# A change to a kernel

A Trainium2 kernel in raw Bass. Each change is traced through the code before it is run; then its result is given, and at the end why.

## The inputs

From the reference program:

~~~python
D_MODEL = 1024
BATCH = 1
SEQ = 256
DEPTH = 2
CTX_LEN = 256
GRID_W = 64
EPS = 1e-6
N_MOD = 6
HEAD_DIM = 64
ATTN_WIDTH = D_MODEL // 2
N_HEADS = ATTN_WIDTH // HEAD_DIM
N_KV_HEADS = 2
Q_PER_KV = N_HEADS // N_KV_HEADS
ROPE_THETA = 10000.0
ATTN_BLOCK = 128
SSD_WIDTH = D_MODEL - ATTN_WIDTH
SSD_HEAD_DIM = 64
SSD_HEADS = SSD_WIDTH // SSD_HEAD_DIM
SSD_GROUPS = 2
HEADS_PER_GROUP = SSD_HEADS // SSD_GROUPS
D_STATE = 128
CONV_WIDTH = 5
SSD_CHUNK = 128
D_FF = -(-8 * D_MODEL // (3 * 256)) * 256
Q_DIM = N_HEADS * HEAD_DIM
KV_DIM = N_KV_HEADS * HEAD_DIM
BC_DIM = SSD_GROUPS * D_STATE
XBC_DIM = SSD_WIDTH + 2 * BC_DIM
IN_DIM = Q_DIM + 2 * KV_DIM + SSD_WIDTH + XBC_DIM + SSD_HEADS
IN_SPLITS = (Q_DIM, Q_DIM + KV_DIM, Q_DIM + 2 * KV_DIM, Q_DIM + 2 * KV_DIM + SSD_WIDTH,
             Q_DIM + 2 * KV_DIM + SSD_WIDTH + XBC_DIM)
N_HEADS_2 = D_MODEL // HEAD_DIM
N_KV_HEADS_2 = 4
GROUP = N_HEADS_2 // N_KV_HEADS_2
RMS_EPS = 1e-6
NEG_INF = -1e30
def setup_inputs(seed=0):
    out = dict(first_inputs(seed))
    for name, value in second_inputs(seed + 1).items():
        if name != "x":
            out[name + "_2"] = value
    return out
def setup_inputs(seed=0):
    import zlib
    import numpy as np
    out = dict(_drawn_inputs(seed))
    spreads = {}
    factors = {'q_norm': 8.0,
     'k_norm': 8.0,
     'conv_b': 3.399,
     'd_skip': 2.742,
     'attn_gain_2': 3.714,
     'b_ada_2': 3.697,
     'kv_gain_2': 8.0,
     'b_kv_ada_2': 8.0,
     'cmp_pe_k_2': 5.642}
    for name, (base, spread) in spreads.items():
        noise = np.random.default_rng([zlib.crc32(name.encode()), seed]).standard_normal(out[name].shape)
        drawn = base * np.exp(spread * noise) if base else spread * noise
        out[name] = jnp.asarray(drawn.astype(out[name].dtype))
    for name, factor in factors.items():
        out[name] = (out[name] * factor).astype(out[name].dtype)
    return out
~~~

## The kernel

This version passes the check below. Parts that the changes do not touch are left out, as marked.

~~~python
import math
import numpy as np
import concourse.bass as bass
from concourse import mybir
F32 = mybir.dt.float32
I32 = mybir.dt.int32
U32 = mybir.dt.uint32
ALU = mybir.AluOpType
ACT = mybir.ActivationFunctionType
AX = mybir.AxisListType.X
P = 128
D = 1024
KD = D // P
# ... lines 14 to 18 left out
HD = 64
LAT, CTX = 0, 1
# ... lines 21 to 25 left out
FCOL = 256
# ... lines 27 to 31 left out
class Engine:
    def __init__(self, nc, engine, name):
        self.e, self.sem, self.n, self.met = engine, nc.alloc_semaphore(name), 0, {}
    def now(self):
        return (self.sem, self.n)
    def wait(self, *marks):
        for sem, value in marks:
            if value > self.met.get(sem.name, 0):
                self.e.wait_ge(sem, value)
                self.met[sem.name] = value
    def op(self, f, *a, after=(), **k):
        self.wait(*after, self.now())
        return self.free(f, *a, **k)
    def free(self, f, *a, **k):
        f(*a, **k).then_inc(self.sem, 1)
        self.n += 1
        return self.now()
class Slot:
    def __init__(self, nc, name, ap):
        self.ap, self.sem, self.n, self.reader = ap, nc.alloc_semaphore(name), 0, None
# ... lines 52 to 54 left out
def constants():
    p = np.arange(P)
    tri = (p[:, None] <= p[None, :]).astype(np.float32)
# ... lines 58 to 75 left out
    sel = np.zeros((2, 2, P), np.float32)
    sel[0, 0], sel[1, 1] = 1.0, 1.0
    c["sel"] = sel
    return c
def build(nc, i, out):
    sp = Engine(nc, nc.sync, "s_sp")
# ... lines 82 to 96 stand in the diff
    arena = sb("arena", [P, 11904])
    work = sb("work", [P, 3072])
    w_slots = [Slot(nc, f"s_w{s}", sb(f"wslot{s}", [P, 4096])) for s in range(2)]
    d_slots = [Slot(nc, f"s_d{s}", sb(f"dslot{s}", [P, 2048])) for s in range(2)]
    ring = {"w": 0, "d": 0}
    psum = nc.alloc_psum_tensor("psum", [P, 8, 512], F32)
    bank_free = [[] for _ in range(8)]
    const = {}
    s_par = nc.alloc_semaphore("s_par")
    par = [0]
    def param(dst, src):
        nc.scalar.dma_start(dst, src).then_inc(s_par, 16)
        par[0] += 16
    for name, arr in constants().items():
        flat = arr.reshape(arr.shape[0], -1)
        buf = sb("c_" + name, list(flat.shape))
        param(buf[:], nc.inline_tensor(flat, name="k_" + name).ap())
        const[name] = buf
    ident, ones = const["ident"], const["ones"]
    tri = const["tri"][:].rearrange("p (d i) -> p d i", d=2)
# ... lines 117 to 120 left out
    sel = const["sel"][:].rearrange("p (s q) -> p s q", s=2)
    ccol = sb("ccol", [P, 3, KD])
    cs = sb("cs", [P, KD, 4])
    gcol = sb("gcol", [P, 9, KD])
    for n, name in enumerate(["c", "c_ctx", "c_2"]):
        src = i[name] if name == "c_ctx" else i[name][0]
        param(ccol[:, n, :], src.rearrange("(p k) -> p k", k=KD))
    gains = [("norm_mix_pre", 0), ("norm_mix_pre", 1), ("norm_ffn_pre", 0), ("norm_ffn_pre", 1),
             ("attn_gain_2", 0), ("attn_gain_2", 1), ("ffn_gain_2", 0), ("ffn_gain_2", 1), ("kv_gain_2", None)]
    for n, (name, l) in enumerate(gains):
        src = i[name] if l is None else i[name][l]
        param(gcol[:, n, :], src.rearrange("(p k) -> p k", k=KD))
    qkn = sb("qkn", [P, 2, 2, HD])
    dtp = sb("dtp", [P, 2, 3, 2, 8])
    ssdn = sb("ssdn", [P, 512])
    for l in range(2):
        param(qkn[:, l, 0, :], i["q_norm"][l].partition_broadcast(P))
        param(qkn[:, l, 1, :], i["k_norm"][l].partition_broadcast(P))
        for d, way in enumerate(("fwd", "bwd")):
# ... lines 140 to 148 stand in the diff
    wr = sb("wr", [P, KD, NEXP])
    param(wr[:], i["moe_w_router_2"][0].rearrange("(p k) e -> p k e", k=KD))
    w2 = sb("w2", [P, 2, 2, HD])
    pe16 = sb("pe16", [16, 2, P])
    for n, kv in enumerate("kv"):
        param(w2[:, n], i[f"cmp_w2_{kv}_2"].rearrange("(c p) d -> p c d", p=P))
        param(pe16[:, n, :], i[f"cmp_pe_{kv}_2"].rearrange("(c a) d -> c (a d)", a=2))
    for s, name in ((LAT, "x"), (CTX, "ctx")):
        param(x[:, s], i[name][0].rearrange("(t p) d -> p t d", p=P))
    convp = sb("convp", [P, 2, KD, 6])
    col = sb("col", [P, 2, 3, 2, KD])
    st = sb("st", [P, 64])
    rope2 = sb("rope2", [P, NT, 2, HD])
    params = (s_par, par[0])
    s_row = nc.alloc_semaphore("s_row")
    rows = [0]
    def meet():
        marks = [e.now() for e in (pe, ve, ac)]
        for e in (pe, ve, ac):
            e.wait(*marks)
    def bank_for_pe(b):
        pe.wait(*bank_free[b])
        return psum[:, b, :]
    def read_by(b, *marks):
        bank_free[b] = list(marks)
    def load_rows(*pairs):
        ac.wait(ve.now(), ac.now())
        for dst, src in pairs:
            nc.scalar.dma_start(dst, src).then_inc(s_row, 16)
            rows[0] += 16
# ... lines 179 to 185 left out
        bk = bank_for_pe(l)
# ... lines 187 to 191 left out
    bk = bank_for_pe(2)
# ... lines 193 to 220 left out
    def w_slot():
        s = w_slots[ring["w"] % 2]
        ring["w"] += 1
        return s
    def fetch(slot, *pairs):
        if slot.reader:
            sp.wait(slot.reader)
        for dst, src in pairs:
# ... lines 229 to 301 stand in the diff
        ac.op(a.activation, dst, m_, ACT.Sqrt, after=[ve.now()])
        ve.op(v.reciprocal, dst, dst, after=[ac.now()])
        ve.op(v.tensor_tensor, m_, m_, dst, ALU.mult)
        ve.op(v.tensor_tensor, m_, m_, dst, ALU.mult)
        ve.op(v.tensor_scalar, m_, m_, -0.5, 1.5, ALU.mult, ALU.add)
        ve.op(v.tensor_tensor, dst, dst, m_, ALU.mult)
    def normed_T(s, which):
        for tt in range(NT):
            ss = st[:, tt:tt + 1]
            ac.op(a.activation, xn[:], x[:, s, tt, :], ACT.Square, accum_out=ss, after=[ve.now(), pe.now()])
            rstd(ss, D, 1)
            ac.op(a.activation, xn[:], x[:, s, tt, :], ACT.Copy, scale=ss, after=[ve.now()])
            for half in range(2):
                bk = bank_for_pe(half)
# ... lines 316 to 325 left out
        for tt in range(NT):
# ... lines 327 to 335 left out
    def product(w, c0, c1, sink, banks):
        wv = w.rearrange("(p k) n -> p k n", k=KD)
        nb = 0
        for c in range(c0, c1, 512):
            n = min(512, c1 - c)
            slot = w_slot()
            tile = slot.ap[:, 0:KD * n].rearrange("p (k n) -> p k n", k=KD)
            pe.wait(fetch(slot, (tile, wv[:, :, c:c + n])))
            pe.wait(ve.now())
            for tt in range(NT):
                b = banks[nb % len(banks)]
                nb += 1
                bk = bank_for_pe(b)
                for k in range(KD):
                    mm = t.matmul(bk[:, 0:n], XT[:, k, tt * P:(tt + 1) * P], tile[:, k, :],
                                  start=(k == 0), stop=(k == KD - 1))
                mm.then_inc(pe.sem, 1)
                pe.n += 1
                sink(tt, c, n, b)
            slot.reader = pe.now()
    def keep_in(buf):
        def sink(tt, c, n, b):
            if tt == 0:
                ac.op(a.activation, buf[:, tt, c:c + n], psum[:, b, 0:n], ACT.Copy, after=[pe.now()])
                read_by(b, ac.now())
            else:
# ... lines 362 to 395 stand in the diff
    def acc_tile(tt):
        return psum[:, 2 * tt:2 * tt + 2, :].rearrange("p b n -> p (b n)")
    names = ["gu", "silu", "h", "tr", "ev", "dn"]
    fs = {n: nc.alloc_semaphore("s_f" + n) for n in names}
    fn = dict.fromkeys(names, 0)
    sg = work[:, 0:512].rearrange("p (t n) -> p t n", t=NT)
    hb = work[:, 512:1024].rearrange("p (t n) -> p t n", t=NT)
    hT = work[:, 1024:2048].rearrange("p (a k q) -> p a k q", a=2, k=2)
    moe_y = cat[:]
    def hold(engine, sem, value):
# ... lines 406 to 411 stand in the diff
                sp.wait(s.reader)
        return ws, ds
    def close_slots(ws, ds, total):
        ring["w"] += total
        ring["d"] += total
        for u in range(2):
            steps_u = (total + 1 - u) // 2
            ws[u].n += 32 * steps_u
            ds[u].n += 16 * steps_u
            ws[u].reader = (fs["gu"], fn["gu"])
            ds[u].reader = (fs["dn"], fn["dn"])
    def ffn(steps, gate_up, down):
        meet()
        base = dict(fn)
        ws, ds = open_slots()
        wn, dn_ = [s.n for s in ws], [s.n for s in ds]
        def value(name, per, i_, plus):
            return i_ * per + (base[name] + plus)
        def landed(n0, per, u, i_):
            return (i_ - u) * (per // 2) + (n0[u] + per)
        def load(i_, u):
            hold(nc.sync, fs["gu"], value("gu", 2, i_, -2))
            tile = ws[u].ap[:].rearrange("p (k c n) -> p k c n", k=KD, c=2)
            for c in range(2):
                nc.sync.dma_start(tile[:, :, c, :], gate_up(c, i_)).then_inc(ws[u].sem, 16)
            hold(nc.sync, fs["dn"], value("dn", 1, i_, -1))
            nc.sync.dma_start(ds[u].ap[:].rearrange("p (k n) -> p k n", k=2), down(i_)).then_inc(ds[u].sem, 16)
        def up(i_, u, tt):
            hold(t, ws[u].sem, landed(wn, 32, u, i_))
            hold(t, fs["h"], value("h", 2, i_, tt - 1))
            for k in range(KD):
                mm = t.matmul(psum[:, 4 + tt, :], XT[:, k, tt * P:(tt + 1) * P],
                              ws[u].ap[:, k * 512:(k + 1) * 512], start=(k == 0), stop=(k == KD - 1))
            mm.then_inc(fs["gu"], 1)
            hold(a, fs["gu"], value("gu", 2, i_, tt + 1))
            hold(a, fs["h"], value("h", 2, i_, tt - 1))
            a.activation(sg[:, tt, :], psum[:, 4 + tt, 0:FCOL], ACT.Silu).then_inc(fs["silu"], 1)
        def hidden(i_, tt):
            hold(v, fs["silu"], value("silu", 2, i_, tt + 1))
            hold(v, fs["tr"], value("tr", 2, i_, tt - 1))
            v.tensor_tensor(hb[:, tt, :], sg[:, tt, :], psum[:, 4 + tt, FCOL:512], ALU.mult).then_inc(fs["h"], 1)
        def turn(i_, u, tt):
            hold(t, fs["h"], value("h", 2, i_, tt + 1))
            hold(t, fs["ev"], value("ev", 2, i_, tt - 1))
            for k in range(2):
                mm = t.transpose(psum[:, 6 + tt, k * P:(k + 1) * P], hb[:, tt, k:FCOL:2], ident[:])
            mm.then_inc(fs["tr"], 1)
            hold(v, fs["tr"], value("tr", 2, i_, tt + 1))
            hold(v, fs["dn"], value("dn", 1, i_, -1))
            v.tensor_copy(hT[:, u, :, tt * P:(tt + 1) * P],
                          psum[:, 6 + tt, 0:256].rearrange("p (k q) -> p k q", k=2)).then_inc(fs["ev"], 1)
        def downs(i_, u, start, stop):
            hold(t, ds[u].sem, landed(dn_, 16, u, i_))
            hold(t, fs["ev"], value("ev", 2, i_, 2))
            for tt in range(NT):
                for k in range(2):
                    for h in range(2):
                        mm = t.matmul(psum[:, 2 * tt + h, :], hT[:, u, k, tt * P:(tt + 1) * P],
                                      ds[u].ap[:, k * D + h * 512:k * D + (h + 1) * 512],
                                      start=start and k == 0, stop=stop and k == 1)
            mm.then_inc(fs["dn"], 1)
        def step(i_, u):
            load(i_, u)
            up(i_, u, 0)
            if not isinstance(i_, int) or i_ > 0:
                turn(i_ - 1, 1 - u, 1)
            hidden(i_, 0)
            up(i_, u, 1)
            hidden(i_, 1)
            turn(i_, u, 0)
# ... lines 482 to 525 left out
    PT = work[:, 1536:2560].rearrange("p (a n) -> p a n", a=2)
    msum = st[:, 16:40]
    def attention(heads, per_kv, qT, kT, keys, vals, bias, finish):
# ... lines 529 to 533 left out
        def scores(u):
# ... lines 535 to 543 left out
            free = [turned[u - 3]] if u >= 3 else []
# ... lines 545 to 566 left out
        def values(u):
# ... lines 568 to 572 left out
            for b in range(nk // P):
                mm = t.matmul(o[:, (h % 8) * HD:(h % 8 + 1) * HD], PT[:, par_, b * P:(b + 1) * P],
                              vals(h // per_kv, b), start=(b == 0), stop=(b == nk // P - 1))
            mm.then_inc(pe.sem, 1)
# ... lines 577 to 613 left out
    dtB = work[:, 1024:2048].rearrange("p (h q) -> p h q", h=8)
    def ssd(l, s, with_y):
        meet()
        ve.op(v.memset, xbcT[:, :, 0:2], 0.0)
        ve.op(v.memset, xbcT[:, :, 258:260], 0.0)
        for b2 in range(0, 8, 2):
            b = (b2 // 2) % 2
            bk = bank_for_pe(b)
            for n in range(4):
                blk, tt = b2 + n // 2, n % 2
                pe.free(t.transpose, bk[:, n * P:(n + 1) * P], proj[:, tt, XBC0 + blk * P:XBC0 + (blk + 1) * P], ident[:])
# ... lines 625 to 647 stand in the diff
        ve.op(v.tensor_scalar, e_, xx, -1.0, None, ALU.mult)
        ve.op(v.tensor_tensor, e_, e_, xx, ALU.min)
        ac.op(a.activation, e_, e_, ACT.Exp, after=[ve.now()])
        ve.op(v.tensor_scalar, u_, e_, 1.0, None, ALU.add, after=[ac.now()])
        ac.op(a.activation, ln, u_, ACT.Ln, after=[ve.now()])
        ve.op(v.tensor_scalar, u_, u_, 1.0, None, ALU.subtract, after=[ac.now()])
        ve.op(v.tensor_scalar, m_, u_, 0.0, None, ALU.is_equal)
        ve.op(v.tensor_tensor, ln, ln, m_, ALU.add)
        ve.op(v.tensor_tensor, ln, ln, e_, ALU.mult)
        ve.op(v.tensor_tensor, u_, u_, m_, ALU.add)
        ve.op(v.reciprocal, u_, u_)
        ve.op(v.tensor_tensor, ln, ln, u_, ALU.mult)
        ve.op(v.tensor_scalar, xx, xx, 0.0, None, ALU.max)
        ve.op(v.tensor_tensor, dt, xx, ln, ALU.add)
# ... lines 662 to 680 stand in the diff
                pe.free(t.matmul, bk[:, 8:16], ones[:], dA, start=True, stop=True)
                acum, tot, dte, ea, cd = (ex[:, 8 * j:8 * j + 8] for j in range(5))
                ve.op(v.tensor_copy, ex[:, 0:16], bk[:, 0:16], after=[pe.now(), ac.now()])
                read_by(0, ve.now())
# ... lines 685 to 688 left out
                xh = xtok[:, tt, :].rearrange("p (h f) -> p h f", f=HD)
                ve.op(v.tensor_tensor, xdt.rearrange("p (h f) -> p h f", f=HD), xh, bc(dtc, 2, HD), ALU.mult)
                ve.op(v.tensor_tensor, xde.rearrange("p (h f) -> p h f", f=HD), xdt.rearrange("p (h f) -> p h f", f=HD),
# ... lines 692 to 705 stand in the diff
                        ve.op(v.tensor_tensor, dec[:, 4 * g:4 * g + 4, :], dec[:, 4 * g:4 * g + 4, :],
                              bc(smat[:, tt, g, :], 1, 4), ALU.mult, after=[ac.now()])
                    o = bank_for_pe(4)
                    pe.wait(ve.now())
                    for h in range(8):
                        pe.free(t.matmul, o[:, h * HD:(h + 1) * HD], dec[:, h, :], xdt[:, h * HD:(h + 1) * HD],
# ... lines 712 to 715 left out
                    else:
                        ve.op(v.tensor_tensor, y, y, o, ALU.add, after=[pe.now()])
                    read_by(4, ve.now())
                    if not fresh:
                        o = bank_for_pe(5)
# ... lines 721 to 741 left out
        if with_y:
            for tt in range(NT):
# ... lines 744 to 749 left out
                ss = st[:, tt:tt + 1]
# ... lines 751 to 753 left out
    def mixer_in(l, s):
        normed_T(s, 0)
        product(i["w_in"][l], 0, IN1, keep_in(proj), [0, 1, 2, 3])
        for tt in range(NT):
# ... lines 758 to 761 left out
            ss = st[:, 0:10]
# ... lines 763 to 770 left out
            heads_T(proj[:, tt, 512:640], tt, 2, kT, 0 if s == CTX else T)
            if s == CTX:
                ve.op(v.tensor_copy, vctx[:, tt, :], proj[:, tt, V0:V0 + 128], after=[ac.now(), pe.now()])
    def mixer(l, s, with_out):
        mixer_in(l, s)
        if with_out:
            nkeys = T if s == CTX else 2 * T
# ... lines 778 to 780 left out
                return proj[:, b - NT, V0 + g * HD:V0 + (g + 1) * HD]
            attention(8, 4, qT, kT, lambda tt: nkeys, vals, None, into_cat)
        ssd(l, s, with_out)
        if with_out:
# ... lines 785 to 791 stand in the diff
        for s in (CTX, LAT):
            mixer(l, s, s == LAT or l == 0)
        for s in ((CTX, LAT) if l == 0 else (LAT,)):
# ... lines 795 to 801 stand in the diff
    keep = off[0]
    kT2 = cut(1024).rearrange("p (g q) -> p g q", g=4)
    iqT = cut(2304).rearrange("p (h q) -> p h q", h=9)
# ... lines 805 to 809 left out
    normed_T(LAT, 0)
    product(i["a_w_in_2"][0], 0, IN2, keep_in(proj2), [0, 1, 2, 3])
    for tt in range(NT):
# ... lines 813 to 820 left out
    for tt in range(NT):
        nk = keys2(tt)
        sc = score[:, tt, 0:nk]
        for h in range(8):
            u = h % 2
            bk = bank_for_pe(u)
            pe.wait(ac.now())
            pe.free(t.matmul, bk[:, 0:nk], iqT[0:HD, h, tt * P:(tt + 1) * P], iqT[0:HD, 8, 0:nk], start=True, stop=True)
            ac.op(a.activation, rel[:, u, 0:nk], bk[:, 0:nk], ACT.Relu, after=[pe.now(), ve.now()])
            read_by(u, ac.now())
            wi = proj2[:, tt, IW0 + h:IW0 + h + 1]
            if h == 0:
                ve.op(v.tensor_scalar, sc, rel[:, u, 0:nk], wi, None, ALU.mult, after=[ac.now()])
            else:
# ... lines 835 to 840 stand in the diff
        ve.op(v.tensor_scalar, sc, left[:, 0:nk], TAKEN / 2, NEG, ALU.is_gt, ALU.mult)
        ve.op(v.tensor_tensor, sc, sc, causal[:, tt, 0:nk], ALU.add)
    meet()
# ... lines 844 to 857 stand in the diff
    ksT = cut(1024).rearrange("p (g q) -> p g q", g=4)
    kwT = cut(1024).rearrange("p (g q) -> p g q", g=4)
    dup = cut(512).rearrange("p (h a f) -> p h a f", h=4, a=2)
# ... lines 861 to 870 left out
    normed_T(LAT, 2)
    product(i["w_kv_2"], 0, 1536, keep_in(kv), [0, 1, 2, 3])
    for tt in range(NT):
# ... lines 874 to 878 left out
    for n in range(2):
        for tt in range(NT):
# ... lines 881 to 894 left out
        slot = w_slot()
        tile = slot.ap[:].rearrange("p (c n) -> p c n", c=16)
        pe.wait(fetch(slot, (tile, i["cmp_w1_%s_2" % "kv"[n]].rearrange("(c p) n -> p c n", p=P))))
        bk = bank_for_pe(3)
# ... lines 899 to 902 left out
        slot.reader = pe.now()
        ac.op(a.activation, hid[0:60], bk[0:60, 0:256], ACT.Gelu_apprx_tanh, after=[pe.now()])
        read_by(3, ac.now())
        bk = bank_for_pe(2)
# ... lines 907 to 911 left out
        bk = bank_for_pe(3)
# ... lines 913 to 926 left out
    for tt in range(NT):
# ... lines 928 to 930 left out
    ve.op(v.tensor_scalar, gcf, gcf, 1.0, None, ALU.add, after=[ac.now()])
    ve.op(v.reciprocal, gcf, gcf)
    for tt in range(NT):
        bk = bank_for_pe(0)
# ... lines 935 to 939 left out
        ve.op(v.tensor_scalar, pc, s3, 0.125, None, ALU.mult, after=[pe.now()])
# ... lines 941 to 944 left out
        ac.op(a.activation, pc, pc, ACT.Exp, after=[ve.now()])
# ... lines 946 to 949 left out
        for h0 in range(0, 16, 4):
# ... lines 951 to 959 left out
            for h in range(4):
                c0 = ((h0 + h) % 8) * HD
                pe.free(t.matmul, o[:, c0:c0 + HD], pcT[0:NCMP, u, h, :], vc[0:NCMP, h0 // 4, :], start=True, stop=True)
            if h0 % 8 == 4:
                ve.wait(pe.now())
                into_cat(tt, h0 - 4, o.rearrange("p (h f) -> p h f", f=HD), cmx[:, 16 + h0 - 4:16 + h0 + 4])
                read_by(4 + h0 // 8, ve.now())
    def add_branch(branch):
        def finish(tt, h0, o, inv):
            ve.op(v.tensor_tensor, inv, inv, gcf[:, tt, 3 * h0 + branch:3 * h0 + branch + 22:3], ALU.mult)
            th = tmp[:, 0:512].rearrange("p (h f) -> p h f", f=HD)
            ve.op(v.tensor_tensor, th, o, bc(inv, 2, HD), ALU.mult)
            dst = cat[:, tt, h0 * HD:(h0 + 8) * HD]
            ve.op(v.tensor_tensor, dst, dst, tmp[:, 0:512], ALU.add)
        return finish
    for branch, kTb, v0 in ((1, ksT, 768), (2, kwT, 1280)):
# ... lines 976 to 982 stand in the diff
    utok = cut(2 * D).rearrange("p (t n) -> p t n", t=NT)
    XTe = cut(D).rearrange("p (k q) -> p k q", k=KD)
    onehot = cut(256).rearrange("p (t q) -> p t q", t=NT)
    gated = cut(256).rearrange("p (t q) -> p t q", t=NT)
    scat = cut(256).rearrange("p (t q) -> p t q", t=NT)
    yexp = cut(D)
# ... lines 989 to 991 left out
    top, topf, one, cnt = (cut(8) for _ in range(4))
    topi, full = sb("topi", [P, 8], U32), sb("full", [P, 1], I32)
    ve.op(v.memset, gate, 0.0)
    ve.op(v.memset, slot_of, -1.0)
    ve.op(v.memset, moe_y, 0.0)
    iota8, iotas = const["iota"][:, 0:8], const["iota"][:]
    for tt in range(NT):
        bk = bank_for_pe(4)
# ... lines 1000 to 1019 left out
    bk = bank_for_pe(4)
# ... lines 1021 to 1033 left out
    for tt in range(NT):
        for half in range(2):
# ... lines 1036 to 1043 left out
    for n in ("onehot", "xsum", "xte", "gated", "scat_t", "scat", "yexp", "back", "ysum"):
        fs[n] = nc.alloc_semaphore("s_m" + n)
        nc.gpsimd.sem_inc(fs[n], 1)
        fn[n] = 1
    s_start = nc.alloc_semaphore("s_start")
# ... lines 1049 to 1052 left out
    def moe(c):
        base = dict(fn)
        ws, ds = open_slots()
# ... lines 1056 to 1058 left out
        def run(e):
# ... lines 1060 to 1063 left out
            def landed(n0, per, u, i_):
                return (e * steps + i_) * (per // 2) + (n0[u] + per - u * (per // 2))
            def load(i_, u):
                nc.sync.wait_ge(fs["gu"], at("gu", i_, -1))
                tile = ws[u].ap[:].rearrange("p (k c n) -> p k c n", k=KD, c=2)
                for g in range(2):
                    src = gv[g][:, bass.ds(e, 1), :, bass.ds(i_ * FCOL, FCOL)].rearrange("p e k n -> p (e k) n")
                    nc.sync.dma_start(tile[:, :, g, :], src).then_inc(ws[u].sem, 16)
            def load_down(i_, u):
                nc.sync.wait_ge(fs["dn"], at("dn", i_, -1))
                nc.sync.dma_start(ds[u].ap[:].rearrange("p (k n) -> p k n", k=2),
                                  dv[:, bass.ds(e * steps + i_, 1)].rearrange("p i k n -> p (i k) n")).then_inc(ds[u].sem, 16)
            def up(i_, u):
                t.wait_ge(ws[u].sem, landed(wn, 32, u, i_))
# ... lines 1078 to 1080 left out
                for k in range(KD):
                    mm = t.matmul(psum[:, 2 + u, :], XTe[:, k, :], ws[u].ap[:, k * 512:(k + 1) * 512],
                                  start=(k == 0), stop=(k == KD - 1))
                mm.then_inc(fs["gu"], 1)
                a.wait_ge(fs["gu"], at("gu", i_, 1))
                a.wait_ge(fs["h"], at("h", i_, -1))
                a.activation(sg1[:, u, :], psum[:, 2 + u, 0:FCOL], ACT.Silu).then_inc(fs["silu"], 1)
            def hidden(i_, u):
                v.wait_ge(fs["silu"], at("silu", i_, 1))
                v.wait_ge(fs["tr"], at("tr", i_, -1))
                v.tensor_tensor(hb1[:, u, :], sg1[:, u, :], psum[:, 2 + u, FCOL:512], ALU.mult).then_inc(fs["h"], 1)
            def turn(i_, u):
                t.wait_ge(fs["h"], at("h", i_, 1))
                t.wait_ge(fs["ev"], at("ev", i_, -1))
                for k in range(2):
                    mm = t.transpose(psum[:, 4 + u, k * P:(k + 1) * P], hb1[:, u, k:FCOL:2], ident[:])
                mm.then_inc(fs["tr"], 1)
                v.wait_ge(fs["tr"], at("tr", i_, 1))
                v.wait_ge(fs["dn"], at("dn", i_, -1))
                v.tensor_copy(hT1[:, u], psum[:, 4 + u, 0:256].rearrange("p (k q) -> p k q", k=2)).then_inc(fs["ev"], 1)
            def downs(i_, u, start=False, stop=False):
                t.wait_ge(ds[u].sem, landed(dn_, 16, u, i_))
# ... lines 1103 to 1105 left out
                for k in range(2):
                    for h in range(2):
                        mm = t.matmul(psum[:, h, :], hT1[:, u, k, :], ds[u].ap[:, k * D + h * 512:k * D + (h + 1) * 512],
                                      start=start and k == 0, stop=stop and k == 1)
                mm.then_inc(fs["dn"], 1)
            def step(i_, u):
                load(i_, u)
                up(i_, u)
                if not isinstance(i_, int) or i_ > 0:
                    load_down(i_ - 1, 1 - u)
                    turn(i_ - 1, 1 - u)
                hidden(i_, u)
                if not isinstance(i_, int) or i_ > 1:
                    downs(i_ - 2, u, start=isinstance(i_, int) and i_ == 2)
# ... lines 1120 to 1135 left out
            for tt in range(NT):
                mm = t.transpose(psum[:, 6, tt * P:(tt + 1) * P], gated[:, tt, :], ident[:])
            mm.then_inc(fs["scat_t"], 1)
            v.wait_ge(fs["scat_t"], of("scat_t", 1, 1))
            v.wait_ge(fs["back"], of("back", 4, 0))
            v.tensor_copy(scat, psum[:, 6, 0:256].rearrange("p (t q) -> p t q", t=NT)).then_inc(fs["scat"], 1)
# ... lines 1142 to 1144 left out
            for h in range(2):
                a.activation(yexp[:, h * 512:(h + 1) * 512], psum[:, h, :], ACT.Copy).then_inc(fs["yexp"], 1)
            t.wait_ge(fs["scat"], of("scat", 1, 1))
            for q in range(4):
# ... lines 1149 to 1157 left out
                v.tensor_tensor(y, y, psum[:, 6 + tt, :], ALU.add).then_inc(fs["ysum"], 1)
        def gather(e, of):
# ... lines 1160 to 1165 left out
            for half in range(2):
                for k in range(4):
                    kk_ = 4 * half + k
                    for tt in range(NT):
                        mm = t.matmul(psum[:, 6 + half, k * P:(k + 1) * P], utok[:, tt, kk_ * P:(kk_ + 1) * P],
                                      onehot[:, tt, :], start=(tt == 0), stop=(tt == NT - 1))
                mm.then_inc(fs["xsum"], 1)
                a.wait_ge(fs["xsum"], of("xsum", 2, 3 + half))
# ... lines 1174 to 1176 left out
        with nc.Fori(0, NEXP) as e:
# ... lines 1178 to 1184 left out
        close_slots(ws, ds, total)
        for e_ in (nc.tensor, nc.vector, nc.scalar):
            e_.wait_ge(fs["ysum"], fn["ysum"])
            e_.wait_ge(fs["xte"], fn["xte"])
    moe(0)
    for e_ in (nc.tensor, nc.vector, nc.scalar, nc.sync, nc.gpsimd):
        e_.wait_ge(ve.sem, ve.n)
# ... lines 1192 to 1198 stand in the diff
        ss = st[:, tt:tt + 1]
        ac.op(a.activation, xn[:], x[:, LAT, tt, :], ACT.Square, accum_out=ss, after=[ve.now()])
        rstd(ss, D, 1)
        ve.op(v.scalar_tensor_tensor, cat[:, tt, :], x[:, LAT, tt, :], ss, prow[:, 0, :], ALU.mult, ALU.mult,
              after=[(s_row, rows[0])])
        nc.sync.wait_ge(ve.sem, ve.n)
        nc.sync.dma_start(ov[:, tt, :], cat[:, tt, :]).then_inc(s_out, 16)
    nc.sync.wait_ge(s_out, 16 * NT)
NAMES = ["x", "c", "ctx", "c_ctx", "w_mod", "b_mod", "norm_mix_pre", "norm_mix_post", "norm_ffn_pre",
         "norm_ffn_post", "w_in", "q_norm", "k_norm", "conv_w", "conv_b", "dt_bias_fwd", "dt_bias_bwd",
         "a_log_fwd", "a_log_bwd", "d_skip", "ssd_norm", "w_out", "w_gate", "w_up", "w_down", "c_2",
         "positions_2", "attn_gain_2", "ffn_gain_2", "w_ada_2", "b_ada_2", "a_w_in_2", "a_w_out_2",
         "b_w_q_2", "b_w_out_2", "kv_gain_2", "w_kv_ada_2", "b_kv_ada_2", "w_kv_2", "cmp_pe_k_2",
# ... lines 1212 to 1229 left out
~~~

## The check

Each version is built for the chip and then run in the instruction-level simulator with its race detector on. The run must end, and the outputs must be finite and agree with the reference within bounds. A version can fail by a data race, a semaphore race, a deadlock, NaN or inf, wrong values, a read of memory that it has not written, or a refusal by the build. The simulator fills memory that was never written with NaN and refuses most reads of bytes that still belong to an earlier tile.

## Change 1, to the kernel above

~~~diff
--- before.py
+++ after.py
@@ -82,15 +82,16 @@
     pe = Engine(nc, nc.tensor, "s_pe")
     ve = Engine(nc, nc.vector, "s_ve")
     ac = Engine(nc, nc.scalar, "s_ac")
+    po = Engine(nc, nc.gpsimd, "s_po")
     v, a, t = nc.vector, nc.scalar, nc.tensor
     def sb(name, shape, dt=F32):
         return nc.alloc_sbuf_tensor(name, shape, dt)
     x = sb("x", [P, 2, NT, D])
-    wide = sb("wide", [P, 6 * D])
+    wide = sb("wide", [P, 5216])
     XT = sb("XT", [P, KD, T])
     cat = sb("cat", [P, NT, D])
-    gates = sb("gates", [2, 2, D])
-    grow = sb("grow", [P, D])
+    stage = sb("stage", [2, 2, 512])
+    grow = sb("grow", [P, 2, D])
     prow = sb("prow", [P, 2, D])
     xn = sb("xn", [P, D])
     tmp = sb("tmp", [P, D])
@@ -140,9 +141,9 @@
             param(dtp[:, l, 0, d, :], i["dt_bias_" + way][l].partition_broadcast(P))
             param(dtp[:, l, 1, d, :], i["a_log_" + way][l].partition_broadcast(P))
         param(dtp[:, l, 2, 0, :], i["d_skip"][l].partition_broadcast(P))
-        stage = (xn, tmp)[l]
-        param(stage[0:5, :], i["conv_w"][l])
-        param(stage[5:6, :], i["conv_b"][l:l + 1])
+        taps = (xn, tmp)[l]
+        param(taps[0:5, :], i["conv_w"][l])
+        param(taps[5:6, :], i["conv_b"][l:l + 1])
     posi = sb("posi", [P, NT], I32)
     with nc.allow_non_contiguous_dma(reason="256 positions"):
         param(posi[:], i["positions_2"][0].rearrange("(t p) -> p t", p=P))
@@ -229,73 +230,119 @@
             nc.sync.dma_start(dst, src).then_inc(slot.sem, 16)
             slot.n += 16
         return (slot.sem, slot.n)
-    s_mod = nc.alloc_semaphore("s_mod")
-    s_modv = nc.alloc_semaphore("s_modv")
-    mods = [0]
-    def modulation(w, b, tiles, first, m_rows):
-        modrow = wide[0:m_rows, 0:tiles * 512]
-        meet()
-        load_rows((modrow, b.partition_broadcast(m_rows)))
-        ve.wait((s_row, rows[0]))
-        wv = w.rearrange("(p k) n -> p k n", k=KD)
-        base = mods[0]
-        slots = [w_slot(), w_slot()]
-        def step(j, u, r):
-            slot = slots[u]
-            if r is None:
-                if slot.reader:
-                    sp.wait(slot.reader)
-                landed = slot.n + 16
-            else:
-                nc.sync.wait_ge(s_mod, j + (base - 1))
-                landed = r * 16 + (slot.n + 16)
-            nc.sync.dma_start(slot.ap[:].rearrange("p (k n) -> p k n", k=KD),
-                              wv[:, :, bass.ds(j * 512, 512)]).then_inc(slot.sem, 16)
-            t.wait_ge(slot.sem, landed)
-            if r is not None:
-                t.wait_ge(s_modv, j + (base - 1))
-            for k in range(KD):
-                mm = t.matmul(psum[0:m_rows, 6 + u, :], cs[:, k, first:first + m_rows],
-                              slot.ap[:, k * 512:(k + 1) * 512], start=(k == 0), stop=(k == KD - 1))
-            mm.then_inc(s_mod, 1)
-            v.wait_ge(s_mod, j + (base + 1))
-            dst = wide[0:m_rows, bass.ds(j * 512, 512)]
-            v.tensor_tensor(dst, dst, psum[0:m_rows, 6 + u, :], ALU.add).then_inc(s_modv, 1)
+    s_bias = [nc.alloc_semaphore(f"s_bias{u}") for u in range(2)]
+    s_kept = [nc.alloc_semaphore(f"s_kept{u}") for u in range(2)]
+    kept_n, bias_n = [0, 0], [0, 0]
+    mod_tile = [0]
+    jobs = [("mod0", i["w_mod"][0], i["b_mod"][0], 12, 0, 2), ("mod1", i["w_mod"][1], i["b_mod"][1], 12, 0, 2),
+            ("ada0", i["w_ada_2"][0], i["b_ada_2"][0], 12, 2, 1),
+            ("kv", i["w_kv_ada_2"], i["b_kv_ada_2"], 4, 2, 1), ("ada1", i["w_ada_2"][1], i["b_ada_2"][1], 12, 2, 1)]
+    row_of = {j[0]: nc.dram_tensor("rows_" + j[0], (j[5], j[3] * 512), F32).ap() for j in jobs}
+    ended = {}
+    def d_slot():
+        s = d_slots[ring["d"] % 2]
+        ring["d"] += 1
+        return s
+    def modulations():
+        halves = [(job, j, half) for job in jobs for j in range(job[3]) for half in range(2)]
+        tiles = {}
+        def fetch_half(n):
+            (name, w, b, nt, first, m), j, half = halves[n]
+            slot = tiles[n] = d_slot()
+            if slot.reader:
+                po.wait(slot.reader)
+            wv = w.rearrange("(p k) n -> p k n", k=KD)
+            nc.gpsimd.dma_start(slot.ap[:].rearrange("p (k n) -> p k n", k=4),
+                                wv[:, 4 * half:4 * half + 4, j * 512:(j + 1) * 512]).then_inc(slot.sem, 16)
+            slot.n += 16
+        def look_ahead(n):
+            while ahead[0] < min(n + 1, len(halves)):
+                fetch_half(ahead[0])
+                ahead[0] += 1
+        for n, ((name, w, b, nt, first, m), j, half) in enumerate(halves):
+            look_ahead(n)
+            u = mod_tile[0] % 2
+            rows_ = stage[0:m, u, :]
+            slot = tiles.pop(n)
+            if half == 0:
+                po.wait((s_kept[u], kept_n[u]))
+                nc.gpsimd.dma_start(rows_, b[j * 512:(j + 1) * 512].partition_broadcast(m)).then_inc(s_bias[u], 16)
+                bias_n[u] += 16
+            if allow_ahead[0]:
+                look_ahead(n + 1)
+            for k in range(4):
+                if k == 0:
+                    pe.wait((slot.sem, slot.n))
+                if half == 0 and k == 0:
+                    pe.wait(*bank_free[7])
+                mm = t.matmul(psum[0:m, 7, :], cs[:, 4 * half + k, first:first + m], slot.ap[:, k * 512:(k + 1) * 512],
+                              start=(half == 0 and k == 0), stop=(half == 1 and k == 3))
+                if k == 3:
+                    mm.then_inc(pe.sem, 1)
+                    pe.n += 1
+                    slot.reader = pe.now()
+                    if half == 1:
+                        ve.op(v.tensor_tensor, rows_, rows_, psum[0:m, 7, :], ALU.add, after=[pe.now(), (s_bias[u], bias_n[u])])
+                        read_by(7, ve.now())
+                        po.wait(ve.now())
+                        nc.gpsimd.dma_start(row_of[name][0:m, j * 512:(j + 1) * 512], rows_).then_inc(s_kept[u], 16)
+                        kept_n[u] += 16
+                        mod_tile[0] += 1
+                        if j == nt - 1:
+                            ended[name] = [(s_kept[x_], kept_n[x_]) for x_ in range(2)]
+                yield (n, k)
+    allow_ahead, ahead = [True], [0]
+    progress = modulations()
+    at_half = [None]
+    def fill(n):
+        for _ in range(n):
+            at_half[0] = next(progress, None)
+            if at_half[0] is None:
+                return
+    def settle():
+        allow_ahead[0] = False
+        while at_half[0] and at_half[0] != (ahead[0] - 1, 3) or (at_half[0] and at_half[0][0] % 2 == 0):
+            fill(1)
+        allow_ahead[0] = True
+    s_col = nc.alloc_semaphore("s_col")
+    cols_n = [0]
+    s_grow = [nc.alloc_semaphore(f"s_grow{u}") for u in range(2)]
+    grow_n, grow_of, grow_free = [0, 0], [], [None, None]
+    def load_columns(job, m, *parts):
+        while job not in ended:
+            fill(1)
+        po.wait(*ended[job], ve.now(), ac.now())
+        for which, blk, gain in parts:
+            for s in range(m):
+                for c, row in ((1, blk), (0, blk + 1)):
+                    nc.gpsimd.dma_start(col[:, s, which, c, :], row_of[job][s, row * D:(row + 1) * D].rearrange(
+                        "(p k) -> p k", k=KD)).then_inc(s_col, 16)
+                    cols_n[0] += 16
+        for which, blk, gain in parts:
+            for s in range(m):
+                c0 = col[:, s, which, 0, :]
+                ve.op(v.scalar_tensor_tensor, c0, c0, 1.0, gcol[:, gain, :], ALU.add, ALU.mult, after=[(s_col, cols_n[0])])
+    def ask_gates(job, *uses):
+        grow_of.extend((job, s, blk) for s, blk in uses)
         for u in range(2):
-            step(u, u, None)
-            slots[u].n += 16
-        if tiles > 2:
-            with nc.Fori(0, tiles // 2 - 1) as r:
-                for u in range(2):
-                    step(r * 2 + (2 + u), u, r)
-            for u in range(2):
-                slots[u].n += 16 * (tiles // 2 - 1)
-        mods[0] = base + tiles
-        for u in range(2):
-            slots[u].reader = (s_mod, mods[0])
-        for e in (pe, ve, ac):
-            e.wait((s_modv, mods[0]))
-    def columns(dst, row0, m_rows):
-        bk = bank_for_pe(5)
-        for k in range(KD):
-            pe.free(t.matmul, bk[:, k * m_rows:(k + 1) * m_rows], wide[0:m_rows, row0 + k:row0 + D:KD],
-                    ident[0:m_rows, 0:m_rows], start=True, stop=True)
-        for s in range(m_rows):
-            ve.op(v.tensor_copy, dst(s), bk[:, s:KD * m_rows:m_rows], after=[pe.now()])
-        read_by(5, ve.now())
-    def norm_columns(which, row_shift, row_scale, gain, m_rows):
-        columns(lambda s: col[:, s, which, 1, :], row_shift, m_rows)
-        columns(lambda s: col[:, s, which, 0, :], row_scale, m_rows)
-        for s in range(m_rows):
-            c0 = col[:, s, which, 0, :]
-            ve.op(v.scalar_tensor_tensor, c0, c0, 1.0, gcol[:, gain, :], ALU.add, ALU.mult)
-    def layer_modulation(w, b, first, m_rows, mix_gain, ffn_gain):
-        modulation(w, b, 12, first, m_rows)
-        norm_columns(0, 0, D, mix_gain, m_rows)
-        norm_columns(1, 3 * D, 4 * D, ffn_gain, m_rows)
-        for n, row in enumerate((2 * D, 5 * D)):
-            ve.op(v.tensor_copy, gates[0:m_rows, n, :], wide[0:m_rows, row:row + D])
-        meet()
+            next_gate(u)
+    def next_gate(u):
+        if grow_of and len([1 for x_ in asked if x_[1] == u]) == 0:
+            job, s, blk = grow_of.pop(0)
+            po.wait(*ended[job])
+            if grow_free[u]:
+                po.wait(grow_free[u])
+            nc.gpsimd.dma_start(grow[:, u, :], row_of[job][s, blk * D:(blk + 1) * D].partition_broadcast(P)).then_inc(s_grow[u], 16)
+            grow_n[u] += 16
+            asked.append(((job, s, blk), u))
+    asked = []
+    def take_gate():
+        _, u = asked[0]
+        return grow[:, u, :], (s_grow[u], grow_n[u])
+    def gate_read():
+        _, u = asked.pop(0)
+        grow_free[u] = ve.now()
+        next_gate(u)
     def rstd(dst, n, width):
         m_ = st[:, 48:48 + width]
         ve.op(v.tensor_scalar, m_, dst, 1.0 / n, EPS, ALU.mult, ALU.add, after=[ac.now()])
@@ -362,34 +409,27 @@
                 ve.op(v.tensor_copy, buf[:, tt, c:c + n], psum[:, b, 0:n], after=[pe.now()])
                 read_by(b, ve.now())
         return sink
-    def gate_row(s, n):
-        for h in range(2):
-            bk = bank_for_pe(6 + h)
-            pe.wait(ve.now())
-            pe.free(t.matmul, bk, sel[0:2, s, :] if s is not None else ones[0:1, :],
-                    gates[0:2, n, h * 512:(h + 1) * 512] if s is not None else gates[0:1, n, h * 512:(h + 1) * 512],
-                    start=True, stop=True)
-            ve.op(v.tensor_copy, grow[:, h * 512:(h + 1) * 512], bk, after=[pe.now()])
-            read_by(6 + h, ve.now())
     def add_normed(s, n):
-        gate_row(s, n)
-        ve.op(v.tensor_tensor, grow[:], grow[:], prow[:, n, :], ALU.mult, after=[(s_row, rows[0])])
+        g, there = take_gate()
+        ve.op(v.tensor_tensor, g, g, prow[:, n, :], ALU.mult, after=[(s_row, rows[0]), there])
         for tt in range(NT):
-            acc = psum[:, 2 * tt:2 * tt + 2, :].rearrange("p b n -> p (b n)")
+            acc = acc_tile(tt)
             ss = st[:, tt:tt + 1]
             ac.op(a.activation, xn[:], acc, ACT.Square, accum_out=ss, after=[ve.now(), pe.now()])
             rstd(ss, D, 1)
-            ve.op(v.scalar_tensor_tensor, tmp[:], acc, ss, grow[:], ALU.mult, ALU.mult, after=[pe.now()])
+            ve.op(v.scalar_tensor_tensor, tmp[:], acc, ss, g, ALU.mult, ALU.mult, after=[pe.now()])
             for b in (2 * tt, 2 * tt + 1):
                 read_by(b, ve.now(), ac.now())
             ve.op(v.tensor_tensor, x[:, s, tt, :], x[:, s, tt, :], tmp[:], ALU.add)
-    def add_gated(n, source):
-        gate_row(None, n)
+        gate_read()
+    def add_gated(source):
+        g, there = take_gate()
         for tt in range(NT):
-            ve.op(v.tensor_tensor, tmp[:], source(tt), grow[:], ALU.mult, after=[pe.now()])
+            ve.op(v.tensor_tensor, tmp[:], source(tt), g, ALU.mult, after=[pe.now(), there])
             for b in (2 * tt, 2 * tt + 1):
                 read_by(b, ve.now())
             ve.op(v.tensor_tensor, x[:, LAT, tt, :], x[:, LAT, tt, :], tmp[:], ALU.add)
+        gate_read()
     def project_out(w):
         cat_T()
         product(w, 0, D, lambda tt, c, n, b: None, [0, 2, 1, 3])
@@ -406,6 +446,7 @@
         if not isinstance(value, int) or value > 0:
             engine.wait_ge(sem, value)
     def open_slots():
+        settle()
         ws, ds = [w_slots[(ring["w"] + u) % 2] for u in range(2)], [d_slots[(ring["d"] + u) % 2] for u in range(2)]
         for s in ws + ds:
             if s.reader:
@@ -625,23 +666,24 @@
             ac.op(a.activation, xbcT[:, b2:b2 + 2, 2:258], bk.rearrange("p (b q) -> p b q", b=2), ACT.Copy, after=[pe.now()])
             read_by(b, ac.now())
         for b in range(8):
+            fill(3)
             acc_ = convT[:, b, :]
             ve.op(v.tensor_scalar, acc_, xbcT[:, b, 0:T], convp[:, l, b, 0:1], None, ALU.mult, after=[ac.now()])
             for j in range(1, 5):
                 ve.op(v.scalar_tensor_tensor, acc_, xbcT[:, b, j:j + T], convp[:, l, b, j:j + 1], acc_, ALU.mult, ALU.add)
             ac.op(a.activation, acc_, acc_, ACT.Silu, bias=convp[:, l, b, 5:6], after=[ve.now()])
         for tt in range(NT):
-            bk = bank_for_pe(2)
+            bk = bank_for_pe(6)
             pe.wait(ac.now())
             for b in range(4):
                 pe.free(t.transpose, bk[:, b * P:(b + 1) * P], convT[:, b, tt * P:(tt + 1) * P], ident[:])
             ve.op(v.tensor_copy, xtok[:, tt, :], bk, after=[pe.now()])
-            read_by(2, ve.now())
-            bk = bank_for_pe(3)
+            read_by(6, ve.now())
+            bk = bank_for_pe(4)
             for b in range(2):
                 pe.free(t.transpose, bk[:, b * P:(b + 1) * P], convT[:, 4 + b, tt * P:(tt + 1) * P], ident[:])
             ve.op(v.tensor_copy, btok[:, tt, :], bk[:, 0:256], after=[pe.now()])
-            read_by(3, ve.now())
+            read_by(4, ve.now())
         xx, e_, u_, ln, m_, dt, dtA, sp_ = (dts[:, n] for n in range(8))
         for d in range(2):
             ve.op(v.tensor_tensor, xx[:, :, d, :], proj[:, :, DT0:DT0 + 8], bc(dtp[:, l, 0, d, :], 1, NT), ALU.add)
@@ -662,19 +704,20 @@
         for d in range(2):
             ve.op(v.tensor_tensor, dtA[:, :, d, :], dt[:, :, d, :], bc(dtp[:, l, 1, d, :], 1, NT), ALU.mult)
         if with_y:
-            bk = bank_for_pe(2)
+            bk = bank_for_pe(6)
             pe.wait(ac.now())
             for n in range(4):
                 tt, g = n // 2, n % 2
                 pe.free(t.matmul, bk[:, n * P:(n + 1) * P], convT[:, 4 + g, tt * P:(tt + 1) * P],
                         convT[:, 6 + g, tt * P:(tt + 1) * P], start=True, stop=True)
             ve.op(v.tensor_copy, smat, bk.rearrange("p (t g q) -> p t g q", t=2, g=2), after=[pe.now()])
-            read_by(2, ve.now())
+            read_by(6, ve.now())
         for d in range(2):
             for n, tt in enumerate((0, 1) if d == 0 else (1, 0)):
                 fresh = s == CTX and n == 0
                 last = s == LAT and n == 1
                 dA, dtc = dtA[:, tt, d, :], dt[:, tt, d, :]
+                fill(2)
                 bk = bank_for_pe(0)
                 pe.wait(ve.now())
                 pe.free(t.matmul, bk[:, 0:8], tri[:, d, :], dA, start=True, stop=True)
@@ -692,14 +735,15 @@
                       bc(dte, 2, HD), ALU.mult, after=[ac.now()])
                 if with_y:
                     ve.op(v.tensor_copy, dtB, bc(dA, 2, P))
-                    pe.wait(*bank_free[6], *bank_free[7], ve.now())
+                    pe.wait(*bank_free[2], *bank_free[3], ve.now())
                     for h in range(8):
-                        pe.free(t.matmul, psum[:, 6 + h // 4, (h % 4) * P:(h % 4 + 1) * P], dtB[:, h, :], tri[:, d, :],
+                        pe.free(t.matmul, psum[:, 2 + h // 4, (h % 4) * P:(h % 4 + 1) * P], dtB[:, h, :], tri[:, d, :],
                                 start=True, stop=True)
-                    pair = psum[:, 6:8, :].rearrange("p b (h q) -> p (b h) q", q=P)
+                    pair = psum[:, 2:4, :].rearrange("p b (h q) -> p (b h) q", q=P)
                     ve.op(v.tensor_tensor, dec, pair, bc(acum, 2, P), ALU.subtract, after=[pe.now()])
-                    read_by(6, ve.now())
-                    read_by(7, ve.now())
+                    read_by(2, ve.now())
+                    read_by(3, ve.now())
+                    fill(6)
                     ve.op(v.tensor_tensor, dec, dec, bc(trineg[:, d, :], 1, 8), ALU.add)
                     ac.op(a.activation, dec, dec, ACT.Exp, after=[ve.now()])
                     for g in range(2):
@@ -785,7 +829,9 @@
             project_out(i["w_out"][l])
             add_normed(s, 0)
     for l in range(2):
-        layer_modulation(i["w_mod"][l], i["b_mod"][l], 0, 2, l, 2 + l)
+        job = f"mod{l}"
+        load_columns(job, 2, (0, 0, l), (1, 3, 2 + l))
+        ask_gates(job, *((CTX, 2), (LAT, 2), (CTX, 5), (LAT, 5)) if l == 0 else ((LAT, 2), (LAT, 5)))
         load_rows((ssdn[:], i["ssd_norm"][l].partition_broadcast(P)),
                   (prow[:, 0, :], i["norm_mix_post"][l].partition_broadcast(P)),
                   (prow[:, 1, :], i["norm_ffn_post"][l].partition_broadcast(P)))
@@ -795,7 +841,8 @@
             normed_T(s, 1)
             dense(i["w_gate"][l], i["w_up"][l], i["w_down"][l])
             add_normed(s, 1)
-    layer_modulation(i["w_ada_2"][0], i["b_ada_2"][0], 2, 1, 4, 6)
+    load_columns("ada0", 1, (0, 0, 4), (1, 3, 6))
+    ask_gates("ada0", (0, 2), (0, 5))
     off[0] = 0
     proj2 = wide[:, 0:NT * IN2].rearrange("p (t n) -> p t n", t=NT)
     qT2 = cut(4096).rearrange("p (h q) -> p h q", h=16)
@@ -835,6 +882,7 @@
                 ve.op(v.scalar_tensor_tensor, sc, rel[:, u, 0:nk], wi, sc, ALU.mult, ALU.add, after=[ac.now()])
         ve.op(v.tensor_tensor, sc, sc, causal[:, tt, 0:nk], ALU.add)
         ve.op(v.tensor_copy, left[:, 0:nk], sc)
+        fill(20)
         for _ in range(TOPK // 8):
             ve.op(v.max, m8, left[:, 0:nk])
             ve.op(v.match_replace, left[:, 0:nk], m8, left[:, 0:nk], TAKEN)
@@ -844,14 +892,14 @@
     attention(16, 4, qT2, kT2, keys2, lambda g, b: proj2[:, b, DV0 + g * HD:DV0 + (g + 1) * HD],
               lambda tt: score[:, tt, :], into_cat)
     project_out(i["a_w_out_2"][0])
-    add_gated(0, acc_tile)
+    add_gated(acc_tile)
     normed_T(LAT, 1)
     dense(i["ffn_w_gate_2"][0], i["ffn_w_up_2"][0], i["ffn_w_down_2"][0])
-    add_gated(1, acc_tile)
-    modulation(i["w_kv_ada_2"], i["b_kv_ada_2"], 4, 2, 1)
-    norm_columns(2, 0, D, 8, 1)
+    add_gated(acc_tile)
+    load_columns("kv", 1, (2, 0, 8))
+    load_columns("ada1", 1, (0, 0, 5), (1, 3, 7))
+    ask_gates("ada1", (0, 2), (0, 5))
     meet()
-    layer_modulation(i["w_ada_2"][1], i["b_ada_2"][1], 2, 1, 5, 7)
     off[0] = keep
     kv = wide[:, 0:NT * 1536].rearrange("p (t n) -> p t n", t=NT)
     projq = wide[:, 3072:3072 + NT * IN3].rearrange("p (t n) -> p t n", t=NT)
@@ -976,7 +1024,7 @@
         attention(16, 4, qT2, kTb, keys2, lambda g, b: kv[:, b, v0 + g * HD:v0 + (g + 1) * HD],
                   lambda tt: causal[:, tt, :], add_branch(branch))
     project_out(i["b_w_out_2"][0])
-    add_gated(0, acc_tile)
+    add_gated(acc_tile)
     normed_T(LAT, 1)
     load_rows((prow[:, 0, :], i["final_gain_2"].partition_broadcast(P)))
     off[0] = 0
@@ -1192,7 +1240,7 @@
     overfull = nc.values_load(full[0:1, 0:1], min_val=0, max_val=1)
     with nc.If(overfull > 0):
         moe(1)
-    add_gated(1, lambda tt: moe_y[:, tt, :])
+    add_gated(lambda tt: moe_y[:, tt, :])
     s_out = nc.alloc_semaphore("s_out")
     ov = out[0].rearrange("(t p) d -> p t d", p=P)
     for tt in range(NT):
~~~

### Trace

**Step 1. The hunks in order.**
- Buffers: `po` wraps the GpSimd queue. `wide` goes from 6144 to 5216 columns, `gates` goes, `stage` [2,2,512] comes, `grow` gets two halves.
- The conv staging variable is renamed to `taps`.
- `modulation`, `columns`, `norm_columns` and `layer_modulation` become a generator over bank 7, the `d` slots, DRAM tensors `rows_*`, and semaphores `s_bias`, `s_kept`, `s_col`, `s_grow`.
- `gate_row` (banks 6, 7) becomes `take_gate`/`gate_read`.
- `open_slots` calls `settle()`.
- `ssd`: bank 2 to 6, bank 3 to 4, the pair 6:8 to 2:4, plus `fill` calls.
- Call sites: `load_columns`, `ask_gates`, `fill(20)`, `add_gated` without an index.

**Step 2. Space and names.** Per partition, the old sum is 6144 + 2048 + 1024 = 9216 words; the new is 5216 + 1024 + 2048 = 8288. SBUF use falls. Does 5216 hold every view of `wide`? The largest printed one is `wide[:, 3072:3072 + NT * IN3]`. IN3 is not printed; 16 heads of 64 plus 48 gates gives 1072, and 3072 + 2144 = 5216 exactly. With IN1 = 2312, `proj` needs 4624. The views fit. `taps` avoids the clash with the new `stage`; the conv lines that read xn and tmp are left out.

**Step 3. Halves and slots.** The jobs have 12+12+12+4+12 = 52 tiles, so 104 halves.
- n=0: `look_ahead(0)` fetches half 0 into d0, then `look_ahead(1)` fetches half 1 into d1; neither has a reader.
- n=1: half 2 goes to d0 after `po.wait(slot.reader)`, PE's mark from n=0, already emitted.
- n=50: half 51 waits for half 49's reader.
- n=103: `min(n + 1, len(halves))` stops the fetching.

PE waits `(slot.sem, slot.n)`. Could `slot.n` already count the next load of that slot? That load is n+2, fetched in iteration n+1 at the earliest, after this wait. No. Every wait names an earlier mark, so no cycle arises between the GpSimd queue, PE and DVE.

**Step 4. `stage` and its two semaphores.** Tile 2 (u=0) waits `s_kept[0]` at 16, loads the bias so `s_bias[0]` reaches 32, DVE adds, `po.wait(ve.now())`, and the store takes `s_kept[0]` to 32. Each new bias DMA follows the previous store, which follows DVE's wait on the previous bias. Different increments cannot meet one wait. The add has one PSUM input, fp32, and partitions starting at 0 on both sides, so its operands are legal.

**Step 5. `settle`, with real numbers.** `load_columns("mod0")` ends at (23,3) with half 24 fetched. In layer 0, one `ssd` with output fills 8·3 + 4·(2+6) = 56 steps, and two fill 112 = 28 halves, reaching (51,3) with `ahead` = 53. Since (51,3) is not (52,3), the loop continues; half 52 is even, so it continues through 53. There `look_ahead(53)` makes `ahead` 54, and (53,3) stops it. No fetched half remains unread and no group stays open in bank 7 when the FFN begins. `sp.wait(s.reader)` then sees PE's marks for both `d` slots, and `dn_` is taken after `open_slots`. After the FFN the reader is `fs["dn"]`, on which the next `fetch_half` waits. The handover of `dslot` between queues closes.

**Step 6. Bank 7 inside `ffn`.** `meet()` comes before `open_slots()`, so the settling DVE add of tile 26 comes after the meeting. Can PE's `turn(0, u, 1)` overwrite `psum[:, 7]` while that add reads it? The transpose holds `fs["h"]` at base+2. That is raised by `hidden(0, 1)`, a DVE instruction queued behind the add. The Trainium skill's PSUM page states that VectorE's queue is strict FIFO. The add has therefore finished reading before `h` counts 2. This is a write after a read, not a read of DVE's result. Ordered, through DVE's queue rather than a direct mark.

**Step 7. Bank 7 held open elsewhere.** `fill` can suspend a tile between halves while other PE work runs. The Trainium skill says a `first_mm` clears the bank's `has_written` bits over the written quadrants, so another group started in bank 7 on the open sum's quadrant would damage it. Printed users of bank 7 are the FFN and MoE only: `gate_row` is gone and the ssd pair is on 2 and 3. The indexer uses banks 0 and 1, compression's printed lines 0, 2, 3, 4 and 5. Banks inside `attention`, `heads_T`, and the left-out ssd lines are not printed; that remains open. MoE starts after `load_columns("ada1")`, which exhausts all 104 halves.

**Step 8. Moved ssd banks.** xtok and smat use bank 6 through `bank_for_pe(6)`/`read_by(6, ...)`. btok uses bank 4, whose `read_by(4, ...)` precedes `o = bank_for_pe(4)`. The pair waits `*bank_free[2], *bank_free[3]` and records both afterwards. Each printed move carries its wait along.

**Step 9. Columns.** The source `"(p k) -> p k"` puts element 8p+k at [p,k], the same as the old strided slice `row0 + k : row0 + D : KD`. c=1 gets the shift row `blk`, c=0 the scale row `blk + 1`. Overwriting `col` waits `ve.now(), ac.now()`; DVE waits the whole `s_col` total. `normed_T` begins with an ACT op after `ve.now()`, which passes that order on. For ada1, `po` waits for DVE's kv op, so `s_col` is not raised beside kv's wait.

**Step 10. Gates.** Layer 0: u0 = (CTX,2), u1 = (LAT,2). The first `gate_read` frees u0 and loads (CTX,5); the second loads (LAT,5) into u1. Consumption order is CTX and LAT mixer, then CTX and LAT FFN, which agrees. Layer 1 asks for two LAT rows and skips the CTX output. Reloads wait `grow_free[u]`; reads wait `there`. ada0 and ada1 use 2 then 5.

**Step 11. Waits that left with the removed code.** The old `modulation` began with `meet()`. Who now orders PE's first read of `cs` after its writer? The printed generator waits only for the slot and bank 7. The lines that write `cs` and the PE work after them are left out, so this cannot be settled. For `wide`, `normed_T` crosses ACT and DVE before `product` writes, and `ffn` still meets.

**Step 12. Weighing.** No printed line yields a certain fault. The riskiest printed access is the transpose into bank 7 after settling, closed by `hold(t, fs["h"], value("h", 2, i_, tt + 1))` with DVE's FIFO. Residual risks are the unseen `cs` ordering and unseen users of bank 7. The forecast is a pass.

Verdict before the run: it passes the check (chance of passing: 69 in 100).

### Result

The version failed with a data race.

~~~text
RaceCondition: Single-core race (core 0)
READ(cs) without proper synchronization with prior op WRITE(cs) which is Activation instruction #49, but this READ is only synchronized with Activation instructions through #0.
Prior Instruction I-100 : ACT Activation wait:S[s_par]>=768 out=[dt.float32@cs_set:[[32, 128], [1, 3], [4, 8]]] in=[dt.float32@ccol_set:[[24, 128], [1, 24]], 0, 1, 0] func=ActivationFunctionType.Silu  update:S[s_ac]++1
Current Instruction I-172 :  PE Matmult wait:S[s_d0]>=16 out=[dt.float32@psum_set+3584:[[4096, 2], [1, 512]]] in=[dt.float32@dslot0_set:[[2048, 128], [1, 512]], dt.float32@cs_set:[[32, 128], [1, 2]]] start_tensor_calc=True stop_tensor_calc=False tile_size=(128, 32) tile_position=(0, 0) 
~~~

## Trying a fix

Step 11 left this open. PE's I-172 waits only for `s_d0` at 16, while the Silu I-100 that writes `cs` announces itself on `s_ac`. A repair must restore the lost `meet()`; `load_columns`, which issues the first `fill`, takes the removed `modulation`'s place at every job.

~~~diff
--- before.py
+++ after.py
@@ -310,4 +310,5 @@
     grow_n, grow_of, grow_free = [0, 0], [], [None, None]
     def load_columns(job, m, *parts):
+        meet()
         while job not in ended:
             fill(1)
~~~

The first `fill` runs inside `load_columns("mod0", ...)`, so PE now waits for `s_ac` past the Silu before any matmul reads `cs`, and DVE is ordered behind the same marks before it reads `gcol`. `meet()` takes only marks already emitted, so no deadlock arises; no buffer or count changes. What remains is a fault hidden behind this early one, such as an unseen use of bank 7. A pass is likelier than not. Chance of passing: 80 in 100.

The patched version stopped with an error in the simulator.

~~~text
RuntimeError: Attempt to update semaphore #107 s_d0 but it's being used by a software dma
~~~

### A second try, on top of the first

The `cs` race is gone; the run got past it to a fault it hid. The message says that `s_d0` (#107) is updated while a software DMA uses it. Change 1's `fetch_half` makes `nc.gpsimd.dma_start` increment `slot.sem` of a `d` slot; the Trainium skill's DMA page counts DMAs issued from GpSimd as software-generated. The first `ffn` then issues `nc.sync.dma_start(ds[u].ap...)` with `then_inc(ds[u].sem, 16)`: a hardware-generated DMA raises the same semaphore. `s_d1` has the same slip, and so would MoE's `load_down`. The generator needs its own semaphore and count per slot, which keeps its loads on the GpSimd queue. Among printed lines, `s_bias`, `s_kept`, `s_col` and `s_grow` are raised by GpSimd DMAs only.

~~~diff
--- before.py
+++ after.py
@@ -234,4 +234,6 @@
     s_kept = [nc.alloc_semaphore(f"s_kept{u}") for u in range(2)]
     kept_n, bias_n = [0, 0], [0, 0]
+    for u, s in enumerate(d_slots):
+        s.half_sem, s.half_n = nc.alloc_semaphore(f"s_half{u}"), 0
     mod_tile = [0]
     jobs = [("mod0", i["w_mod"][0], i["b_mod"][0], 12, 0, 2), ("mod1", i["w_mod"][1], i["b_mod"][1], 12, 0, 2),
@@ -254,6 +256,6 @@
             wv = w.rearrange("(p k) n -> p k n", k=KD)
             nc.gpsimd.dma_start(slot.ap[:].rearrange("p (k n) -> p k n", k=4),
-                                wv[:, 4 * half:4 * half + 4, j * 512:(j + 1) * 512]).then_inc(slot.sem, 16)
-            slot.n += 16
+                                wv[:, 4 * half:4 * half + 4, j * 512:(j + 1) * 512]).then_inc(slot.half_sem, 16)
+            slot.half_n += 16
         def look_ahead(n):
             while ahead[0] < min(n + 1, len(halves)):
@@ -273,5 +275,5 @@
             for k in range(4):
                 if k == 0:
-                    pe.wait((slot.sem, slot.n))
+                    pe.wait((slot.half_sem, slot.half_n))
                 if half == 0 and k == 0:
                     pe.wait(*bank_free[7])
~~~

Each semaphore of a `d` slot is now raised from one queue: `s_half` by GpSimd, `s_d` by SP. `slot.n` counts only SP loads, which is what `landed` needs, and `slot.reader` still orders both hands over the buffer. Two more semaphores likely fit if few are taken past #107. The run has likely passed layer 0's mixers, but later stages, with `fill(20)` leaving a tile open in bank 7, are untested, so some risk remains. Chance of passing: 80 in 100.

The patched version passed the check.

The run confirms both repairs together in the simulator; the patched version was not run on a chip. The patches cure both faults and keep the loads on GpSimd. "A repair must restore the lost `meet()`" is false: a wait of PE alone for `ac.now()` before the first `fill` would order that read. The `meet()` in the four later `load_columns` calls orders more than that read needs; one `meet()` before `for l in range(2):` would cover it too.

## Why change 1 failed

Engines run in parallel and synchronize only through semaphores. Before the change, `modulation` called `meet()` ahead of its matmuls. Its replacement held GpSimd, not PE, for ACT, and only after the first `fill`. Neither `d` slot had a reader at the start, so the first weight DMA carried no order from the writer of `cs` either. A chip could therefore be harmed too: PE may read `cs` before the Silu has written it, giving wrong modulation rows.

The second fault has its own rule, enforced by the simulator: a semaphore in use by a software DMA may not be updated from elsewhere. Before the change, the printed loads into the `d` slots were all issued from `nc.sync`, so each slot's semaphore had one kind of DMA. Correct ordering over the buffer did not satisfy this rule; sharing the bytes is allowed once ordered, but the semaphore had to be separate. The run shows the simulator's refusal and does not show what a chip would do. The message names the semaphore and not the updating instruction; that this is the load in `ffn` is read from the code.

The trace in hindsight. Step 11 reached the first fault, asking "who now orders PE's first read of `cs` after its writer?", but left it unsettled. Step 12 kept it only as a residual risk, ranked another access as riskiest and forecast a pass. PE does not write SBUF, so another agent must write `cs`, and no printed line on the new path gave PE a mark from it. With the writer left out this proved no race, but it was the first risk to rank. Step 3 saw that the slots start with no reader, yet did not draw the consequence that the first DMA carries no order from the setup.

Step 5 missed the second fault. It found that "The handover of `dslot` between queues closes", which is right for the bytes, but it did not ask which queues raise the slot's semaphore. `nc.gpsimd.dma_start` in `fetch_half` and `nc.sync.dma_start` in `ffn` are both printed, so with the rule known this could be found by reading. Step 12's "No printed line yields a certain fault" is therefore false under the simulator's rule.

The deciding counts of steps 3 and 5, the 104 halves and settling at `(53,3)`, hold.

To carry over. When a change deletes a wait, find for each operand that it guarded another wait that orders its writer with the engine now reading it, starting with the first instruction issued. A DMA semaphore orders an operand written by another engine only if the queue that issued the DMA had waited for the writer first, directly or through other waits, or, where the issuing engine is itself the writer, through a wait or an explicit drain. When a buffer gains a second issuing queue, check its semaphore as well as its bytes: the simulator refuses a hardware DMA's update of a semaphore that a software DMA uses, so give the two kinds separate ones.
